# A change to a kernel

A Trainium2 kernel in raw Bass. Each change is traced through the code before it is run; then its result is given, and at the end why.

## The inputs

From the reference program:

~~~python
D_MODEL = 1024
BATCH = 1
SEQ = 256
DEPTH = 1
A_HEADS = 8
A_HEAD_DIM = 64
A_WIDTH = A_HEADS * A_HEAD_DIM
MOBA_BLOCK = 256
MOBA_TOPK = 3
MOBA_Q_CHUNK = 32
REL_BUCKETS = 32
REL_MAX_DIST = 128
B_HEADS = 8
B_HEAD_DIM = 64
B_WIDTH = B_HEADS * B_HEAD_DIM
DECAY_LORA = 64
AAA_LORA = 64
GATE_LORA = 160
GN_EPS = 64e-5
COL_A = 3 * A_WIDTH
COL_B = 3 * B_WIDTH + DECAY_LORA + AAA_LORA + GATE_LORA
COL_G = 2 * D_MODEL
TOTAL_IN = COL_A + COL_B + COL_G
PEER_HEADS = 8
PEER_NKEYS = 128
PEER_EXPERTS = PEER_NKEYS * PEER_NKEYS
PEER_TOPK = 16
PEER_QDIM = 256
PEER_HALF = PEER_QDIM // 2
PEER_CHUNK = 128
RMS_EPS = 1e-6
NEG = -1e30
kernel_name = 'moba_rwkv7_peer_hybrid'
_drawn_inputs = setup_inputs
def setup_inputs(seed: int = 0) -> dict:
    key = jax.random.key(seed)
    ks = jax.random.split(key, 26)
    f32 = jnp.float32
    L = DEPTH
    def nrm(k, shape, scale):
        return jax.random.normal(k, shape, f32) * scale
    ratio = jnp.arange(B_WIDTH, dtype=f32) / (B_WIDTH - 1)
    return {
        'x': nrm(ks[0], (BATCH, SEQ, D_MODEL), 1.0),
        'norm1_g': 1.0 + nrm(ks[1], (L, D_MODEL), 0.02),
        'w_in': nrm(ks[2], (L, D_MODEL, TOTAL_IN), D_MODEL ** -0.5),
        'rwkv_mu': jax.random.uniform(ks[3], (L, COL_B), f32),
        'w0': (-6.5 + 5.0 * ratio ** 0.85)[None, :] + nrm(ks[4], (L, B_WIDTH), 0.1),
        'w_lora_up': nrm(ks[5], (L, DECAY_LORA, B_WIDTH), 0.1),
        'a0': nrm(ks[6], (L, B_WIDTH), 0.1),
        'a_lora_up': nrm(ks[7], (L, AAA_LORA, B_WIDTH), AAA_LORA ** -0.5),
        'g_lora_up': nrm(ks[8], (L, GATE_LORA, B_WIDTH), GATE_LORA ** -0.5),
        'k_k': 0.85 + nrm(ks[9], (L, B_WIDTH), 0.05),
        'k_a': 1.0 + nrm(ks[10], (L, B_WIDTH), 0.05),
        'r_k': nrm(ks[11], (L, B_HEADS, B_HEAD_DIM), 0.1),
        'lnx_g': 1.0 + nrm(ks[12], (L, B_WIDTH), 0.02),
        'lnx_b': nrm(ks[13], (L, B_WIDTH), 0.02),
        'w_proj_a': nrm(ks[14], (L, A_WIDTH, D_MODEL), A_WIDTH ** -0.5),
        'w_proj_b': nrm(ks[15], (L, B_WIDTH, D_MODEL), B_WIDTH ** -0.5),
        'w_out': nrm(ks[16], (L, D_MODEL, D_MODEL), D_MODEL ** -0.5),
        'norm2_g': 1.0 + nrm(ks[17], (L, D_MODEL), 0.02),
        'peer_wq': nrm(ks[18], (L, D_MODEL, PEER_HEADS * PEER_QDIM), D_MODEL ** -0.5),
        'peer_subkeys': nrm(ks[19], (L, PEER_HEADS, 2, PEER_NKEYS, PEER_HALF), PEER_HALF ** -0.5),
        'peer_u': nrm(ks[20], (L, PEER_EXPERTS, D_MODEL), D_MODEL ** -0.5),
        'peer_v': nrm(ks[21], (L, PEER_EXPERTS, D_MODEL), 0.5),
        'rel_bias': nrm(ks[22], (A_HEADS, REL_BUCKETS), 0.5),
        'normf_g': 1.0 + nrm(ks[23], (D_MODEL,), 0.02),
    }
def setup_inputs(seed=0):
    import zlib
    import numpy as np
    out = dict(_drawn_inputs(seed))
    spreads = {}
    factors = {'lnx_g': 2.976, 'lnx_b': 2.873, 'normf_g': 2.902}
    for name, (base, spread) in spreads.items():
        noise = np.random.default_rng([zlib.crc32(name.encode()), seed]).standard_normal(out[name].shape)
        drawn = base * np.exp(spread * noise) if base else spread * noise
        out[name] = jnp.asarray(drawn.astype(out[name].dtype))
    for name, factor in factors.items():
        out[name] = (out[name] * factor).astype(out[name].dtype)
    return out
~~~

## The kernel

This version passes the check below. Parts that the changes do not touch are left out, as marked.

~~~python
import math
from contextlib import ExitStack
import concourse.bass as bass
from concourse import mybir
F32 = mybir.dt.float32
F32R = mybir.dt.float32r
F16 = mybir.dt.float16
U32 = mybir.dt.uint32
ALU = mybir.AluOpType
ACT = mybir.ActivationFunctionType
AX_X = mybir.AxisListType.X
P = 128
T = 256
NT = T // P
D = 1024
KT = D // P
HEADS = 8
HD = 64
W = HEADS * HD
CT = W // P
LORA = 64
GLORA = 160
NMIX = 15
NB_GATE = 16
MIX_AT = [0, 1, 2, 3, 4, 5, 6, 7, 8, 9, 11, 13, 15, 16, 17]
GATE_AT = [10, 12, 14] + list(range(30, 43))
U_QKV = 18
ACT_IN = 2 * CT + NB_GATE
U_PROJ = NMIX + ACT_IN + CT
LO_FIRST = 1
PLAIN_UNITS = 6
NKEYS = 128
TOPK = 16
LO_QUERY = 3
RMS_EPS = 1e-6
GN_EPS = 64e-5
NEG = -1e30
LOWEST = -3.0e38
RAW = 4
HALF = NKEYS // 2
PICKS_AT = 12
GATE_UNIT = 2.0 ** 14
V_N1, V_N2 = 0, 8
V_W0, V_A0, V_KK, V_KA, V_RK, V_LG, V_LB = 16, 20, 24, 28, 32, 36, 40
V_MU = 44
NVEC = V_MU + NMIX
V_KEEP = NVEC
C_ID, C_CEN, C_BLK, C_IOTA, C_M4, C_NM1, C_LV = 0, 128, 256, 384, 512, 1280, 1536
LEVELS = [2, 4, 8, 16, 32, 64]
NCONST = C_LV + 128 * len(LEVELS)
def block_program(nc, x_t, w_in, w_proj, w_out, w_q, u_t, v_t, vecs, gain_row, lora_wa, lora_g, rel_bias_t, bucket_onehot,
                  consts, subkeys_t, out):
    with ExitStack() as ctx:
        def sb(name, shape, dt=F32):
            return ctx.enter_context(nc.sbuf_tensor(name, shape, dt))
        def sem(name):
            return ctx.enter_context(nc.semaphore(name))
        arena_at = -(-nc.sbuf_base // 32) * 32
        arena = sb("arena", [P, P * T])
        xT = sb("xT", [P, KT, T])
        xh = sb("xh", [P, KT, T], F32R)
        xl = sb("xl", [P, KT, T], F32R)
# ... lines 63 to 80 left out
        small = sb("small", [P, 96])
# ... lines 82 to 84 left out
        PS = ctx.enter_context(nc.psum_tensor("PS", [P, 8, 512], F32))
        bias_dram = nc.dram_tensor("bias_rows", [HEADS, 512], F32, kind="Internal").ap()
# ... lines 87 to 94 left out
        def area(a, n, *shape):
            v = arena[:, a:a + n]
            if len(shape) == 2:
                return v.rearrange("p (a b) -> p a b", b=shape[1])
            if len(shape) == 3:
                return v.rearrange("p (a b c) -> p a b c", b=shape[1], c=shape[2])
            return v
        early_gates = nc.alloc_sbuf_tensor_at("early_gates", [P, 4, T], F32, offset=early_at)
        late_gates = area(0, 6 * T, 6, T)
        def gate(m):
            if m < 4:
                return early_gates[:, m, :]
            if m < 7:
                return con[:, (C_M4 + T, C_M4 + 2 * T, C_NM1)[m - 4]:][:, 0:T]
            return area(3072 + T * (m - 7), T) if m < 10 else late_gates[:, m - 10, :]
        oh = nc.alloc_sbuf_tensor_at("oh", [P, KT, T], F32R, offset=arena_at + 4 * 4096)
        ol = nc.alloc_sbuf_tensor_at("ol", [P, KT, T], F32R, offset=arena_at + 4 * 6144)
        R0 = 8192
        ones, x_rms, x_root_sb = i1T[:, 0:P], gT[:], i2T[:]
        warm = nc.alloc_sbuf_tensor_at("warm", [P, T], F32R, offset=early_at + 12 * T)
        uh = nc.alloc_sbuf_tensor_at("uh", [P, KT, T], F32R, offset=arena_at + 4 * (R0 + 4096))
        ul = nc.alloc_sbuf_tensor_at("ul", [P, KT, T], F32R, offset=arena_at + 4 * (R0 + 6144))
        sq = area(R0 + 10240, 2048, KT, T)
        xn = area(R0 + 15360, 2048, KT, T)
        normed = (sq, xn)
        qA, kA = area(3072, 1024, CT, T), area(4096, 1024, CT, T)
        Sb = area(0, 3072, HEADS, 384)
        vtokA = area(5120, 1024, NT, W)
        PT2 = area(7168, 1024, HEADS, P)
        PT01 = hot[:].rearrange("p a b c d -> p (a b c d)").rearrange("p (h k) -> p h k", h=HEADS)
        mixw, mixg = area(R0 + 21504, 256, 1, T), area(R0 + 21760, 512, 2, T)
        kB, vB, rB = area(R0 + 16384, 1024, CT, T), area(R0 + 17408, 1024, CT, T), area(R0 + 18432, 1024, CT, T)
        mix = [mixw[:, 0, :]] + [kB[:, c, :] for c in range(CT)] + [mixg[:, c, :] for c in range(2)]
        mix += [rB[:, c, :] for c in range(CT)] + [vB[:, c, :] for c in range(CT)]
        rowsb = area(R0 + 1024, 512)
        relb = area(R0 + 1536, 8)
        lwa = area(R0 + 22528, 512)
# ... lines 132 to 134 left out
        def slot(n):
            return area(R0 + 1024 * n, 1024, CT, T)
        gB, bonus, bh, kh, vtok = slot(0), slot(1), slot(4), slot(5), area(R0 + 6144, 1024, NT, W)
        KR = area(R0 + 2048, 2048, CT, 2, T)
# ... lines 139 to 141 left out
        Lz = area(R0 + 10240, CT * 257, CT, 257)
# ... lines 143 to 145 left out
        grow = PS[:, 4:6, :].rearrange("p b (c t) -> p (b c) t", c=2)
# ... lines 147 to 151 left out
        WT = area(R0 + 18432, 1024, 8, P)
        VT = [area(R0 + 19456, 1024, 8, P), area(R0 + 20480, 1024, 8, P)]
# ... lines 154 to 156 left out
        ST = area(R0 + 24064, 512, 2, CT, HD)
# ... lines 158 to 163 left out
        S = area(22528, 4096, 2, 16, P)
# ... lines 165 to 176 left out
        def query_reversed(a):
            return a.rearrange("p (n t) -> p n t", t=P)[:, :, ::-1]
        def crossing(a, n):
            if n == HD:
                return a[:, :, HD:P]
            return a.rearrange("p a (j b) -> p (a j) b", b=4 * n)[:, :, n:3 * n]
        def staying(a, n):
            if n == HD:
                return a[:, :, 0:HD]
            return a.rearrange("p a (j k n) -> p (a j) k n", k=4, n=n)[:, :, 0::3, :]
        def pairs(q):
            return slice(2 * q, 2 * q + 2)
        def turn(a):
            return a.rearrange("p c (n t) -> p c n t", t=P)
        def columns(a, m):
            return a[..., ::-1] if chunk_head(m)[1] else a
        def bcast4(a):
            return con[:, a:a + P].unsqueeze(1).to_broadcast([P, 4, P])
# ... lines 195 to 210 left out
        sq_made, ss_made, rms_ps, scaled = sem("sq_made"), sem("ss_made"), sem("rms_spread"), sem("scaled")
        xh_made, xl_dve, xl_pool = sem("xh_made"), sem("xl_made_by_vector"), sem("xl_made_by_gpsimd")
# ... lines 213 to 225 left out
        mid_made, e_made, kk_sq, g_lor_ps = sem("mid_made"), sem("e_made"), sem("kk_sq"), sem("lora_g_ps")
# ... lines 227 to 253 left out
        U_OUT = U_PROJ + KT
        U_Q = U_OUT + KT
        U_U = U_Q + 2 * HEADS
        U_V = U_U + NKEYS
        def unit_bank(g):
            if g in MIX_AT:
                return MIX_AT.index(g) % 3
            if g == 30:
                return 5
            return g % 2 if g >= U_QKV else 3
        def copied(g):
            return 2 + g + 1 - len([u for u in MIX_AT + list(range(26, 30)) if u <= g])
        block = ctx.enter_context(nc.Block())
        @block.sync
        def _(sp):
            def load(src, j):
                sp.dma_start(raw[:, j, :], src).then_inc(landed[j], 16)
            for q in (0, 2, 3):
                sp.dma_start(xT[:, 2 * q:2 * q + 2, :], x_t[:, 2 * q:2 * q + 2, :]).then_inc(x_in[q], 16)
            for j in range(RAW):
                load(w_in[j], j)
# ... lines 275 to 323 left out
        def _(pe):
            mm = nc.tensor.matmul
            LO_POOL_IN = U_Q - LO_FIRST + LO_QUERY
            LO_DVE_Q = LO_FIRST - LO_QUERY - U_Q
            LO_DVE_V = LO_FIRST + 2 * HEADS - LO_QUERY - (U_V + 2)
            LO_POOL_V = LO_POOL_IN + NKEYS
            def splits_ready(g, lo_sem, lo_count):
                pe.wait_ge(hi_made, g + 1)
                pe.wait_ge(lo_sem, lo_count)
            def product(ps, s, mh, ml, k0=0, k1=KT, tile_ready=None):
                for k in range(k0, k1):
                    if tile_ready:
                        tile_ready(k)
                    c = slice(P * k, P * k + P)
                    mm(ps, hi[:, s, c], mh[:, k, :], start=(k == k0), stop=False)
                    mm(ps, hi[:, s, c], ml[:, k, :], start=False, stop=False)
                    last = mm(ps, lo[:, s, c], mh[:, k, :], start=False, stop=(k == k1 - 1))
                return last
            def spread_rms(bank):
                pe.wait_ge(root_made, 1)
                for t in range(NT):
                    last = mm(PS[:, bank, P * t:P * t + P], rms[:, t:t + 1].to_broadcast([P, P]), ident, start=True,
                              stop=True)
                last.then_inc(rms_ps, 1)
            def low_part_made(n):
                def wait(k):
                    if n == 0:
                        pe.wait_ge(xl_dve, k + 1)
                    elif k < XL_POOL:
                        pe.wait_ge(xl_pool, k + 1)
                    else:
                        pe.wait_ge(xl_dve, KT + k - XL_POOL + 1)
                return wait
            pe.sem_inc(act_evac, 2)
# ... lines 358 to 385 left out
            def in_unit(g, tile_ready=None):
                splits_ready(g, lo_pool, g + 1 - LO_FIRST)
                before = [p for p in range(g) if unit_bank(p) == unit_bank(g) and p not in range(26, 30)]
                if before and before[-1] in MIX_AT:
                    pe.wait_ge(mix_made, MIX_AT.index(before[-1]) + 1)
                elif before:
                    pe.wait_ge(act_evac, copied(before[-1]))
                if g < PLAIN_UNITS:
                    product(PS[:, unit_bank(g), 0:T], g % 4, uh, ul).then_inc(unit_done, 1)
                else:
                    product(PS[:, unit_bank(g), 0:T], g % 4, xh, xl, tile_ready=tile_ready).then_inc(unit_done, 1)
            def units(*gs):
                for g in gs:
                    in_unit(g)
            pe.wait_ge(lora_in, 80)
            pe.wait_ge(dve_step, REL_ROW)
            mm(PS[0:8, 3, :], relb[0:33, 0:8], bonehot[0:33, :], start=True, stop=True).then_inc(rows_ps, 1)
            units(3, 4)
            pe.wait_ge(lor_act, 1)
            pe.wait_ge(rows_sb, 1)
            for c in range(CT):
                col, o = slice(P * c, P * c + P), slice(T * (c % 2), T * (c % 2) + T)
                b = 3 + 2 * (c // 2)
                mm(PS[:, b, o], lwa[0:LORA, col], mixw[0:LORA, 0, :], start=True, stop=True)
                last = mm(PS[:, b + 1, o], lwa[LORA:P, col], mixw[LORA:P, 0, :], start=True, stop=True)
                if c % 2:
                    last.then_inc(lor_ps, 1)
            units(5)
            in_unit(6, low_part_made(0))
            def head_sums(banks, src, done):
                for c in range(CT):
                    last = mm(PS[:, banks[c // 2], T * (c % 2):T * (c % 2) + T], blk, src[:, c, :], start=True,
                              stop=True)
                    if c % 2:
                        last.then_inc(done, 1)
# ... lines 421 to 483 left out
            def flip(q):
                for i in range(2):
                    last = nc.tensor.transpose(PS[:, q, P * i:P * i + P], WT[:, 2 * q + i, :], ident)
                last.then_inc(flip_ps, 1)
# ... lines 488 to 512 left out
            def p_turned(*heads):
                pe.wait_ge(vA_sb, 2)
                for h in heads:
                    pe.wait_ge(p_made, 2 * h + 2)
                    if h >= 2:
                        pe.wait_ge(pt_sb, 2 * (h - 1))
                    for n in range(3):
                        last = nc.tensor.transpose(PS[:, 6 + h % 2, P * n:P * n + P], Sb[:, h, P * n:P * n + P], ident)
                    last.then_inc(pt_ps, 1)
# ... lines 522 to 591 left out
            for g in range(U_OUT, U_Q):
# ... lines 593 to 598 left out
                product(PS[:, OUT_BANKS[k % 4], 0:T], g % 4, xh, xl,
                        tile_ready=(lambda k: pe.wait_ge(y_made, k + 1)) if k == 0 else None).then_inc(unit_done, 1)
            def query_unit(i, j, tile_ready=None, first=False):
                if first and j == 0:
                    splits_ready(U_Q, lo_dve, LO_FIRST + 1)
                elif first:
                    splits_ready(U_Q + j, lo_pool, U_Q - LO_FIRST + j)
                else:
                    splits_ready(4 * i + (U_Q + j), lo_dve, 4 * i + (U_Q + j + 1 + LO_DVE_Q))
                pe.wait_ge(act_evac, 4 * i + (ACT_IN + j + 1))
                product(PS[:, j % 2, 0:T], (U_Q + j) % 4, oh, ol, tile_ready=tile_ready).then_inc(unit_done, 1)
# ... lines 610 to 635 left out
            def expert_unit(i, j, tile_ready=None):
                splits_ready(4 * i + (U_U + j), lo_pool, 4 * i + (LO_POOL_IN + j + 1))
                product(PS[:, U_BANKS[j], 0:T], (U_U + j) % 4, xh, xl, tile_ready=tile_ready).then_inc(unit_done, 1)
            def gated_unit(i, j):
                n = 4 * i + (j - HALF)
                expert_unit(i, j)
                pe.wait_ge(hot_made, n + 1)
                pe.wait_ge(low_made, n + 1)
                pe.wait_ge(gates_used, n + 1)
                for k in range(4):
                    o = PS[:, 2 + j % 2, P * k:P * k + P]
                    mm(o, oh1[:, j % 2, k, :], oh2[:, j % 2, k, :], start=True, stop=False)
                    last = mm(o, oh1_low[:, j % 2, k, :], oh2[:, j % 2, k, :], start=False, stop=True)
                last.then_inc(hot_ps, 1)
# ... lines 650 to 678 left out
            def residual(n):
                for b in (2 * n, 2 * n + 1):
                    for k in range(4):
                        mm(PS[:, b, P * k:P * k + P], xT[:, 4 * (b % 2) + k, P * n:P * n + P], ident, start=(k == 0),
                           stop=False, skip_group_check=True)
            def accumulate(j, b, last=False):
                w, o = (U_V + j) % 4, PS[:, b, :]
                t = slice(P * (b // 2), P * (b // 2) + P)
                c = slice(512 * (b % 2), 512 * (b % 2) + 512)
                mm(o, gh[:, j, t], hi[:, w, c], start=False, stop=False, skip_group_check=True)
                mm(o, gl[:, j, t], hi[:, w, c], start=False, stop=False, skip_group_check=True)
                return mm(o, gh[:, j, t], lo[:, w, c], start=False, stop=last, skip_group_check=True)
            def operands_ready(i, j):
                splits_ready(4 * i + (U_V + j), lo_dve, 4 * i + (U_V + j + 1 + LO_DVE_V))
                pe.wait_ge(gh_made, 4 * i + (j + 1))
                pe.wait_ge(gl_made, 4 * i + (j + 1))
            def whole_unit(i, j):
                operands_ready(i, j)
                for b in range(4):
                    last = accumulate(j, b)
                last.then_inc(unit_done, 1)
# ... lines 700 to 728 left out
        @block.scalar
        def _(act):
            def make_hi(G, j):
                act.wait_ge(landed[j], 16 * G + 16)
                nc.scalar.copy(hi[:, j, :], raw[:, j, :]).then_inc(hi_made, 1)
            def hi_ahead(base, i, j):
                make_hi(i + (base + j + 2) // 4, (base + j + 2) % 4)
            def rms_root():
                act.wait_ge(inv_made, 1)
                nc.scalar.activation(rms[:, 0:2], rms[:, 0:2], ACT.Sqrt).then_inc(root_made, 1)
            def operand_high(n, k0=0, k1=KT):
                for k in range(k0, k1):
                    act.wait_ge(scaled, KT * n + k + 1)
                    nc.scalar.copy(xh[:, k, :], normed[n][:, k, :]).then_inc(xh_made, 1)
            nc.scalar.dma_start(vec[:, 0:NVEC], vecs).then_inc(vec_in, 16)
            nc.scalar.dma_start(xT[:, 2:4, :], x_t[:, 2:4, :]).then_inc(x_in[1], 16)
            nc.scalar.preload_act_table(ACT.Sqrt)
            act.wait_ge(vec_in, 16)
            for q in range(4):
                act.wait_ge(x_in[q], 16)
                for k in (2 * q, 2 * q + 1):
                    nc.scalar.activation(uh[:, k, :], xT[:, k, :], ACT.Copy, scale=vec[:, V_N1 + k:V_N1 + k + 1]
                                         ).then_inc(uh_made, 1)
            make_hi(0, 0)
            act.wait_ge(ss_ps, 1)
            act.wait_ge(eps_made, 2)
            nc.scalar.activation(x_root_sb, PS[:, 7, 0:T], ACT.Sqrt, scale=1.0 / D, bias=rms_eps).then_inc(x_root, 1)
            for j in range(1, RAW):
                make_hi(0, j)
            act.wait_ge(x_rms_made, 1)
            nc.scalar.copy(PS[:, 7, 0:T], x_rms).then_inc(x_inv_made, 1)
            def finished(g):
                if g >= 2:
                    if g != MIX_AT[10]:
                        hi_ahead(g, 0, 0)
                if g < PLAIN_UNITS:
                    act.wait_ge(unit_scaled, g + 1)
                else:
                    act.wait_ge(unit_done, g + 1)
                return PS[:, unit_bank(g), 0:T]
            def mix_evac(*gs):
                for i in gs:
                    nc.scalar.activation(mix[i], finished(MIX_AT[i]), ACT.Copy, scale=vec[:, V_KEEP + i:V_KEEP + i + 1]
                                         ).then_inc(mix_half, 1)
            def evac(*gs):
                for g in gs:
                    c = (g - U_QKV) % CT
                    if g < U_QKV + CT:
                        nc.scalar.copy(query_reversed(qA[:, c, :]), finished(g).rearrange("p (n t) -> p n t", t=P)
                                       ).then_inc(act_evac, 1)
                    else:
                        nc.scalar.copy(kA[:, c, :], finished(g)).then_inc(act_evac, 1)
            def gate_evac(*gs):
                for g in gs:
                    nc.scalar.activation(gate(GATE_AT.index(g)), finished(g), ACT.Sigmoid).then_inc(act_evac, 1)
            def gate_copy(*gs):
                for g in gs:
                    nc.scalar.copy(gate(GATE_AT.index(g)), finished(g)).then_inc(act_evac, 1)
            act.wait_ge(keep_made, 1)
            mix_evac(0)
# ... lines 789 to 795 left out
            act.wait_ge(rows_ps, 1)
            nc.scalar.copy(rowsb[0:HEADS, :], PS[0:HEADS, 3, :]).then_inc(rows_sb, 1)
            mix_evac(3, 4)
            for c2 in range(2):
                act.wait_ge(lor_ps, c2 + 1)
                for dst, v0, b in ((lw, V_W0, 3), (aB, V_A0, 4)):
                    for c in (2 * c2, 2 * c2 + 1):
                        nc.scalar.activation(dst[:, c, :], PS[:, b + 2 * c2, T * (c % 2):T * (c % 2) + T], ACT.Sigmoid,
                                             bias=vec[:, v0 + c:v0 + c + 1]).then_inc(lor_sb, 1)
            mix_evac(5, 6)
            act.wait_ge(mix_made, 7)
# ... lines 807 to 810 left out
                nc.scalar.activation(PS[:, KK_BANKS[b], :], PS[:, KK_BANKS[b], :], ACT.Sqrt).then_inc(kk_root, 1)
            mix_evac(7, 8)
            for b in range(2):
                act.wait_ge(g_lor_ps, b + 1)
                nc.scalar.copy(gB[:, 2 * b:2 * b + 2, :].rearrange("p a b -> p (a b)"), PS[:, 4 + b, :]).then_inc(lor_g, 1)
            mix_evac(9)
            gate_copy(10)
            decay = math.exp(-0.5)
            hi_ahead(MIX_AT[10], 0, 0)
            act.wait_ge(mid_made, 1)
            act.wait_ge(lor_g, 2)
            nc.scalar.activation(fall_0, fall_0, ACT.Exp, scale=decay).then_inc(e_made, 1)
            for c in range(CT):
                for n in range(NT):
                    m, t = 40 + 2 * c + n, slice(P * n, P * n + P)
                    nc.scalar.activation(grow[:, c, t], Lz[:, c, P * n + 1:P * n + P + 1], ACT.Exp, bias=small[:, m:m + 1],
                                         scale=decay).then_inc(e_made, 1)
            mix_evac(10)
            gate_copy(12)
            mix_evac(11)
            act.wait_ge(kk_made, 1)
            for c in range(CT):
                for n in range(NT):
                    m = 32 + 2 * c + n
                    nc.scalar.activation(fall[:, c, n, :], Lz[:, c, P * n + 1:P * n + P + 1], ACT.Exp,
                                         bias=small[:, m:m + 1], scale=-decay).then_inc(e_made, 1)
            gate_copy(14)
            mix_evac(12, 13)
            nc.scalar.activation(small[:, 48:52], small[:, 52:56], ACT.Exp, scale=decay).then_inc(e_made, 1)
            mix_evac(14)
            evac(18, 19, 20, 21)
            for n, dst in enumerate((vtok[:, 0, :], vtok[:, 1, :], tokk, tokb)):
                act.wait_ge(tok_ps, n + 1)
                nc.scalar.copy(dst, PS[:, (6, 7, 2, 3)[n], :]).then_inc(tok_sb, 1)
            evac(*range(22, 26))
            for g in range(26, 30):
                hi_ahead(g, 0, 0)
            act.wait_ge(unit_done, 30)
            for n in range(NT):
                nc.scalar.copy(vtokA[:, n, :], PS[:, 2 + n, :]).then_inc(vA_sb, 1)
            gate_copy(30)
            def exponential(h, n):
                act.wait_ge(sc_max, n + 1)
                a, b = (0, P) if n == 0 else (P, P + T)
                nc.scalar.activation(Sb[:, h, a:b], Sb[:, h, a:b], ACT.Exp, bias=small[:, 8 * n + h:8 * n + h + 1],
                                     accum_out=small[:, 16 + 8 * n + h:17 + 8 * n + h]).then_inc(sc_exp, 1)
            for n in range(4 * len(LEVELS)):
                act.wait_ge(flip_ps, n + 1)
                q = n % 4
                nc.scalar.copy(W8[:, 2 * q:2 * q + 2, :].rearrange("p a b -> p (a b)"), PS[:, q, 0:T]).then_inc(flip_sb, 1)
                if 4 <= n < 20 and q == 3:
                    for e in range(n - 7, n - 3):
                        exponential(e % HEADS, e // HEADS)
            def normalise(*heads):
                act.wait_ge(sum_inv, 1)
                for h in heads:
                    for n, a, b in ((0, 0, P), (1, P, P + T)):
                        nc.scalar.activation(Sb[:, h, a:b], Sb[:, h, a:b], ACT.Copy,
                                             scale=small[:, 16 + 8 * n + h:17 + 8 * n + h]).then_inc(p_made, 1)
            def p_columns(*heads):
                for h in heads:
                    act.wait_ge(pt_ps, h + 1)
                    nc.scalar.copy(PT01[:, h, :], PS[:, 6 + h % 2, 0:T]).then_inc(pt_sb, 1)
                    nc.scalar.copy(PT2[:, h, :], PS[:, 6 + h % 2, T:T + P]).then_inc(pt_sb, 1)
            nc.scalar.preload_act_table(ACT.Sigmoid)
            normalise(0, 1)
# ... lines 877 to 897 left out
            for b in range(2):
                act.wait_ge(var_ps, b + 1)
                nc.scalar.activation(rstd[:, 2 * b:2 * b + 2, :].rearrange("p a b -> p (a b)"), PS[:, 4 + b, :], ACT.Sqrt,
                                     scale=1.0 / HD, bias=gn_eps).then_inc(gn_root, 1)
            def output_high(b):
                act.wait_ge(on_made, b + 1)
                nc.scalar.copy(oh[:, 4 + 2 * b:6 + 2 * b, :].rearrange("p a b -> p (a b)"), PS[:, 6 + b, :]
                               ).then_inc(oh_made, 1)
# ... lines 906 to 912 left out
            for g in range(U_PROJ, U_OUT):
# ... lines 914 to 916 left out
                act.wait_ge(ysum_made, k + 1)
                nc.scalar.copy(xh[:, k, :], PS[:, PROJ_BANKS[k % 4], 0:T]).then_inc(yh_made, 1)
            for g in range(U_OUT, U_Q):
                k = g - U_OUT
                hi_ahead(g, 0, 0)
                h = PS[:, OUT_BANKS[k % 4], 0:T]
                act.wait_ge(h_made, k + 1)
                nc.scalar.activation(oh[:, k, :], h, ACT.Copy, scale=vec[:, V_N2 + k:V_N2 + k + 1]).then_inc(qh_made, 1)
                nc.scalar.copy(xT[:, k, :], h).then_inc(h_kept, 1)
            def query_evac(i, j):
                hi_ahead(U_Q, i, j)
                act.wait_ge(unit_done, 4 * i + (U_Q + j + 1))
                nc.scalar.copy(qT[:, 4 * i + j, :], PS[:, j % 2, 0:T]).then_inc(act_evac, 1)
            nc.scalar.preload_act_table(ACT.Sqrt)
            for j in range(4):
# ... lines 932 to 941 left out
            act.wait_ge(xl_pool, XL_POOL)
            act.wait_ge(xl_dve, 2 * KT - XL_POOL)
            for m in range(8):
                act.wait_ge(score_ps, m + 1)
                nc.scalar.activation(S[:, m // 4, 4 * (m % 4):4 * (m % 4) + 4, :].rearrange("p a b -> p (a b)"),
                                     PS[:, 4 + m % 4, :], ACT.Copy, scale=rms[:, m // 4:m // 4 + 1]).then_inc(score_sb, 1)
            nc.scalar.preload_act_table(ACT.Gelu)
            with act.Fori(0, PICKS_AT) as i:
# ... lines 950 to 954 left out
            act.wait_ge(shift_made, 2)
            nc.scalar.activation(bvs, bvs, ACT.Exp).then_inc(exp_made, 1)
            nc.scalar.preload_act_table(ACT.Gelu)
            for j in range(4):
# ... lines 959 to 967 left out
            def low_one_hots(i, j):
                n = 4 * i + j
                act.wait_ge(hot_made, n + 1)
                for k in range(4):
                    last = nc.scalar.activation(oh1_low[:, j % 2, k, :], oh1[:, j % 2, k, :], ACT.Copy,
                                                scale=gt[:, bass.ds(16 * i + (4 * j + k), 1)])
                last.then_inc(low_made, 1)
            def second_half_gelu(i, j):
                hi_ahead(U_U + HALF, i, j)
                act.wait_ge(unit_done, 4 * i + (U_U + HALF + j + 1))
                h = PS[:, U_BANKS[j], 0:T]
                nc.scalar.activation(h, h, ACT.Gelu).then_inc(act_evac, 1)
# ... lines 980 to 989 left out
            def make_gh(i, j):
                act.wait_ge(unit_done, 4 * i + (U_V + j - 3))
                nc.scalar.copy(gh[:, j % 4, :], coef[:, 4 * i + j, :]).then_inc(gh_made, 1)
            act.wait_ge(gates_used, HALF + 2)
            make_gh(0, 0)
# ... lines 995 to 1004 left out
            def squares(b):
                act.wait_ge(acc_done, b + 1)
                nc.scalar.activation(sq.rearrange("p a b -> p (a b)")[:, 512 * b:512 * b + 512], PS[:, b, :], ACT.Square,
                                     accum_out=rms[:, b:b + 1]).then_inc(fin_sq, 1)
            def root(n):
                act.wait_ge(fin_inv, n + 1)
                nc.scalar.activation(rms[:, 3 * n:3 * n + 1], rms[:, 3 * n:3 * n + 1], ACT.Sqrt).then_inc(fin_root, 1)
# ... lines 1012 to 1018 left out
            act.wait_ge(gained, 1)
            nc.scalar.activation(result[:, 1, 0:512], PS[:, 2, :], ACT.Copy, scale=rms[:, 3:4]).then_inc(fin_act, 1)
            act.wait_ge(fin_act, 1)
            nc.scalar.dma_start(out_tiles[1, :, 0:512], result[:, 1, 0:512]).then_inc(stored, 16)
        @block.gpsimd
        def _(pool):
            def make_lo(base, i, j):
                pool.wait_ge(hi_made, 4 * i + (base + j + 1))
                w = (base + j) % 4
                nc.gpsimd.tensor_tensor(lo[:, w, :], raw[:, w, :], hi[:, w, :].bitcast(F32),
                                        ALU.subtract).then_inc(lo_pool, 1)
            def operand_low():
                for k in range(XL_POOL):
                    pool.wait_ge(xh_made, KT + k + 1)
                    nc.gpsimd.tensor_tensor(xl[:, k, :], xn[:, k, :], xh[:, k, :].bitcast(F32),
                                            ALU.subtract).then_inc(xl_pool, 1)
# ... lines 1035 to 1056 left out
        def _(dve):
            steps = [0]
            def link(ins):
                steps[0] += 1
                ins.then_inc(dve_step, 1)
                dve.wait_ge(dve_step, steps[0])
            V = nc.vector
            def make_lo(base, i, j):
                w = (base + j) % 4
                dve.wait_ge(hi_made, 4 * i + (base + j + 1))
                V.tensor_tensor(lo[:, w, :], raw[:, w, :], hi[:, w, :].bitcast(F32),
                                ALU.subtract).then_inc(lo_dve, 1)
            def per_channel(a):
                return vec[:, a:a + 1]
            def rms_inverse(dst, src, inv):
                link(V.tensor_scalar(dst, src, 1.0 / D, RMS_EPS, ALU.mult, ALU.add))
                V.reciprocal(dst, dst).then_inc(inv, 1)
            def rms_scale(n, gain, bank, k0=0, k1=KT):
                if n:
                    dve.wait_ge(rms_ps, 1)
                for k in range(k0, k1):
                    V.scalar_tensor_tensor(out=normed[n][:, k, :], in0=xT[:, k, :], scalar=per_channel(gain + k),
                                           in1=PS[:, bank, 0:T], op0=ALU.mult, op1=ALU.mult).then_inc(scaled, 1)
            def operand_low(n, k0, k1):
                for k in range(k0, k1):
                    dve.wait_ge(xh_made, KT * n + k + 1)
                    V.tensor_tensor(xl[:, k, :], normed[n][:, k, :], xh[:, k, :].bitcast(F32),
                                    ALU.subtract).then_inc(xl_dve, 1)
            V.memset(warm[:].bitcast(F32), 1.0).then_inc(ones_made, 1)
            V.memset(ones, 1.0).then_inc(ones_made, 1)
            V.memset(lg1, 0.0).then_inc(dve_step, 1)
            V.memset(relb[0:64, :], NEG).then_inc(dve_step, 1)
            steps[0] += 2
            V.memset(gn_eps, GN_EPS).then_inc(eps_made, 1)
            V.memset(rms_eps, RMS_EPS).then_inc(eps_made, 1)
            def square_x(q):
                dve.wait_ge(x_in[q], 16)
                x2 = xT[:, 2 * q:2 * q + 2, :]
                V.tensor_tensor(sq[:, 2 * q:2 * q + 2, :], x2, x2, ALU.mult).then_inc(sq_dve, 1)
            def split_low(*ks):
                for k in ks:
                    dve.wait_ge(uh_made, k + 1)
                    V.scalar_tensor_tensor(out=ul[:, k, :], in0=xT[:, k, :], scalar=per_channel(V_N1 + k),
                                           in1=uh[:, k, :].bitcast(F32), op0=ALU.mult, op1=ALU.subtract).then_inc(ul_made, 1)
            square_x(0)
# ... lines 1102 to 1110 left out
            V.tensor_scalar(vec[:, V_KEEP:V_KEEP + NMIX], vec[:, V_MU:V_MU + NMIX], -1.0, 1.0, ALU.mult,
                            ALU.add).then_inc(keep_made, 1)
            def rescale(g):
                dve.wait_ge(unit_done, g + 1)
                V.tensor_tensor(PS[:, unit_bank(g), 0:T], PS[:, unit_bank(g), 0:T], x_rms, ALU.mult).then_inc(unit_scaled, 1)
            def mix_in(*gs):
                for g in gs:
                    if MIX_AT[g] < PLAIN_UNITS:
                        dve.wait_ge(unit_scaled, g + 1)
                    dve.wait_ge(mix_half, g + 1)
                    V.scalar_tensor_tensor(out=mix[g][:, 1:T], in0=PS[:, unit_bank(MIX_AT[g]), 0:T - 1], scalar=per_channel(V_MU + g),
                                           in1=mix[g][:, 1:T], op0=ALU.mult, op1=ALU.add).then_inc(mix_made, 1)
            dve.wait_ge(x_rms_made, 1)
            rescale(0)
            dve.wait_ge(x_inv_made, 1)
            rms_scale(0, V_N1, 7, 0, 2)
            mix_in(0)
            rms_scale(0, V_N1, 7, 2, 4)
            rescale(1)
            operand_low(0, 0, 2)
            rms_scale(0, V_N1, 7, 4, 8)
            mix_in(1)
            operand_low(0, 2, 4)
            rescale(2)
            operand_low(0, 4, 6)
            mix_in(2)
            operand_low(0, 6, 8)
            rescale(3)
            dve.wait_ge(xl_dve, KT)
            V.memset(scan_ones, 1.0)
            V.memset(Lz[:, :, 0:1], 0.0)
            mix_in(3)
            rescale(4)
            mix_in(4)
            rescale(5)
            dve.wait_ge(mix_made, 5)
            for c in range(CT):
                last = V.tensor_scalar(kk[:, c, :], kB[:, c, :], per_channel(V_KK + c), None, ALU.mult)
            link(last)
            V.tensor_tensor(tmp, kk, kk, ALU.mult).then_inc(kk_sq, 1)
            dve.wait_ge(const_in, 16)
            for c in range(CT):
                last = V.tensor_scalar(blk_rk[:, c, :], blk, per_channel(V_RK + c), None, ALU.mult)
            last.then_inc(blk_made, 1)
            mix_in(5, 6)
            def scan(*cs):
                for c in cs:
                    dve.wait_ge(lor_sb, 4 * (c // 2) + c % 2 + 1)
                    last = V.tensor_tensor_scan(Lz[:, c, 1:T + 1], scan_ones, lw[:, c, :], 0.0, ALU.mult, ALU.add)
                return last
# ... lines 1161 to 1186 left out
            V.tensor_tensor(rk, rB, k2, ALU.mult).then_inc(rkv_made, 1)
            dve.wait_ge(e_made, 1 + 2 * CT)
            V.tensor_tensor(kh, k2, grow, ALU.mult)
            mix_in(11)
# ... lines 1191 to 1193 left out
            mix_in(12)
            dve.wait_ge(e_made, 1 + 4 * CT)
            V.tensor_tensor(turn(KR[:, :, 0, :])[..., 1:P], fall[..., 0:P - 1], turn(kk)[..., 1:P], ALU.mult)
            V.tensor_tensor(KR[:, :, 0, 0:T:P], kk[:, :, 0:T:P], fall_0, ALU.mult)
# ... lines 1198 to 1218 left out
            def triangle(h):
                return mats[:, :, 2, :].rearrange("p (n h c) t -> p h n c t", n=2, h=2)[:, h]
            def chunks(a):
                return a.rearrange("p (n c) t -> p n c t", n=2)
            def bcast8(a):
                return con[:, a:a + P].unsqueeze(1).to_broadcast([P, 8, P])
# ... lines 1225 to 1237 left out
            dve.wait_ge(sc_sb, HEADS)
            V.tensor_reduce(small[:, 0:8], Sb[:, :, 0:P], AX_X, ALU.max, negate=True).then_inc(sc_max, 1)
            V.tensor_reduce(small[:, 8:16], Sb[:, :, P:P + T], AX_X, ALU.max, negate=True).then_inc(sc_max, 1)
            for lv, size in enumerate(LEVELS):
                across = con[:, C_LV + P * lv:C_LV + P * lv + P].unsqueeze(1).to_broadcast([P, 2, P])
# ... lines 1243 to 1255 left out
            dve.wait_ge(sc_exp, 16)
            V.reciprocal(small[:, 16:32], small[:, 16:32]).then_inc(sum_inv, 1)
            for n in range(NT):
                dve.wait_ge(g_ps, n + 1)
# ... lines 1260 to 1277 left out
            def half_bank(b):
                return PS[:, 6 + b, :].rearrange("p (a b) -> p a b", a=2)
# ... lines 1280 to 1302 left out
            def y_low(k):
                dve.wait_ge(yh_made, k + 1)
                V.tensor_tensor(xl[:, k, :], PS[:, PROJ_BANKS[k % 4], 0:T], xh[:, k, :].bitcast(F32),
                                ALU.subtract).then_inc(y_made, 1)
# ... lines 1307 to 1318 left out
            def query_low(k):
                dve.wait_ge(qh_made, k + 1)
                dve.wait_ge(h_kept, k + 1)
                V.scalar_tensor_tensor(out=ol[:, k, :], in0=PS[:, OUT_BANKS[k % 4], 0:T], scalar=per_channel(V_N2 + k),
                                       in1=oh[:, k, :].bitcast(F32), op0=ALU.mult, op1=ALU.subtract).then_inc(ql_made, 1)
            def square(k):
                h = PS[:, OUT_BANKS[k % 4], 0:T]
                dve.wait_ge(h_kept, k + 1)
                V.tensor_tensor(sq[:, k, :], h, xT[:, k, :], ALU.mult).then_inc(sq_made, 1)
            for k in range(KT):
                h = PS[:, OUT_BANKS[k % 4], 0:T]
                dve.wait_ge(unit_done, U_OUT + k + 1)
                V.tensor_tensor(h, xT[:, k, :], h, ALU.add).then_inc(h_made, 1)
                if k:
                    square(k - 1)
# ... lines 1334 to 1338 left out
            dve.wait_ge(sq_made, KT)
            V.tensor_reduce(gt[:], sq.rearrange("p k t -> p t k"), AX_X, ALU.add).then_inc(sums_made, 1)
            dve.wait_ge(ss_made, 1)
            rms_inverse(rms[:, 0:2], PS[:, 7, 0:2], inv_made)
# ... lines 1343 to 1353 left out
            for n in range(NT):
                def top16(values, vals, idx):
                    N = len(values)
# ... lines 1357 to 1397 left out
                b3 = bvs[:, n, :].rearrange("p (h k) -> p h k", k=TOPK)
                V.tensor_copy(small[:, 0:8].unsqueeze(2), b3[:, :, 0:1]).then_inc(dve_step, 1)
                steps[0] += 1
                dve.wait_ge(dve_step, steps[0])
# ... lines 1402 to 1423 left out
            def one_hots(i, j):
                dve.wait_ge(hot_ps, 4 * i + (j + 1))
                for k in range(4):
                    t = 16 * i + (4 * j + k)
                    V.tensor_scalar(oh1[:, j % 2, k, :], iota_ps, i1T[:, bass.ds(t, 1)], gT[:, bass.ds(t, 1)],
                                    ALU.is_equal, ALU.mult)
                V.tensor_tensor(oh2[:, j % 2], iota_ps.unsqueeze(1).to_broadcast([P, 4, P]),
                                i2T[:, bass.ds(16 * i + 4 * j, 4)].unsqueeze(2).to_broadcast([P, 4, P]),
                                ALU.is_equal).then_inc(hot_made, 1)
            def coefficients(i, j):
                n = 4 * i + j
                dve.wait_ge(hot_ps, n + 3)
                dve.wait_ge(coef_made, n + 2)
                c = coef[:, :, bass.ds(4 * n, 4)]
                V.scalar_tensor_tensor(out=c, in0=PS[:, 2 + j % 2, :].rearrange("p (t k) -> p k t", t=4),
                                       scalar=1.0 / GATE_UNIT, in1=c, op0=ALU.mult, op1=ALU.mult).then_inc(gates_used, 1)
                dve.wait_ge(act_evac, n + (2 + ACT_IN + 16 + HALF + 1))
                dve.wait_ge(gates_used, n + 3)
                c = coef[:, n + HALF, :]
                V.tensor_tensor(c, PS[:, U_BANKS[j], 0:T], c, ALU.mult).then_inc(coef_made, 1)
# ... lines 1444 to 1455 left out
            def make_gl(i, j):
                dve.wait_ge(gh_made, 4 * i + (j + 1))
                V.tensor_tensor(gl[:, j, :], coef[:, 4 * i + j, :], gh[:, j, :].bitcast(F32),
                                ALU.subtract).then_inc(gl_made, 1)
# ... lines 1460 to 1483 left out
            link(V.tensor_scalar(rms[:, 3:4], rms[:, 3:4], rms[:, 2:3], 1.0 / D, ALU.add, ALU.mult))
            V.reciprocal(rms[:, 3:4], rms[:, 3:4]).then_inc(fin_inv, 1)
            dve.wait_ge(fin_root, 2)
            V.scalar_tensor_tensor(out=result[:, 1, 512:D], in0=PS[:, 3, :], scalar=rms[:, 3:4], in1=gain_all[:, 512:D],
                                   op0=ALU.mult, op1=ALU.mult).then_inc(fin_sb, 1)
XL_POOL = 5
KK_BANKS = [6, 7]
S_BANKS = [6, 7, 4]
U_BANKS = [0, 1, 4, 5]
PROJ_BANKS = [6, 7, 0, 1]
OUT_BANKS = [2, 3, 4, 5]
REL_ROW = 2
BIAS_OUT, BIAS_IN = 5, 8
MAT_ORDER = [8 * n + 4 * h + c for n in range(2) for c in range(4) for h in range(2)]
def chunk_head(m):
    return m // 8, HD * (m % 8 // 4), m % 4
def shape_constants(np):
    r = np.arange(P)
    c = np.zeros((P, NCONST), np.float32)
    c[:, C_ID:C_ID + P] = np.eye(P)
    c[:, C_CEN:C_CEN + P] = np.eye(P) - (r[:, None] // HD == r[None, :] // HD) / HD
    c[:, C_BLK:C_BLK + P] = r[:, None] // HD == r[None, :] // HD
    c[:, C_IOTA:C_IOTA + P] = r[None, :]
    strict, incl = r[None, :] > r[:, None], r[None, :] >= r[:, None]
    for n, m in enumerate((strict, incl, strict[:, ::-1], incl[:, ::-1], strict.T, incl.T)):
        c[:, C_M4 + P * n:C_M4 + P * n + P] = m
    def lower_left(n):
        t, s = r[:, None], r[None, :]
        return (t // (2 * n) == s // (2 * n)) & (t // n % 2 == 1) & (s // n % 2 == 0)
# ... lines 1513 to 1529 left out
def kernel(**inputs):
# ... lines 1531 to 1535 left out
    def units(w):
        n = w.shape[1] // P
        return _np.ascontiguousarray(w.reshape(KT, P, n, P).transpose(2, 1, 0, 3)).reshape(n, P, D)
    def cols(a):
        return a.reshape(-1, P).T
# ... lines 1541 to 1577 left out
    for name, a in arrays.items():
        a = _np.ascontiguousarray(a)
        sent[f"in_{name}"] = a
        args.append(nc.dram_tensor(f"in_{name}", a.shape, _mybir.dt.from_np(a.dtype), kind="ExternalInput").ap())
    args.append(nc.dram_tensor("out_0", (T, D), F32, kind="ExternalOutput").ap())
# ... lines 1583 to 1586 left out
~~~

## The check

Each version is built for the chip and then run in the instruction-level simulator with its race detector on. The run must end, and the outputs must be finite and agree with the reference within bounds. A version can fail by a data race, a semaphore race, a deadlock, NaN or inf, wrong values, a read of memory that it has not written, or a refusal by the build. The simulator fills memory that was never written with NaN and refuses most reads of bytes that still belong to an earlier tile.

## Change 1, to the kernel above

~~~diff
--- before.py
+++ after.py
@@ -116,7 +116,8 @@
         ul = nc.alloc_sbuf_tensor_at("ul", [P, KT, T], F32R, offset=arena_at + 4 * (R0 + 6144))
         sq = area(R0 + 10240, 2048, KT, T)
         xn = area(R0 + 15360, 2048, KT, T)
-        normed = (sq, xn)
+        def normed(n, k):
+            return xn[:, k, :] if n else PS[:, 4 + k // 2 % 3, T * (k % 2):T * (k % 2) + T]
         qA, kA = area(3072, 1024, CT, T), area(4096, 1024, CT, T)
         Sb = area(0, 3072, HEADS, 384)
         vtokA = area(5120, 1024, NT, W)
@@ -403,6 +404,7 @@
             units(3, 4)
             pe.wait_ge(lor_act, 1)
             pe.wait_ge(rows_sb, 1)
+            pe.wait_ge(xl_dve, KT)
             for c in range(CT):
                 col, o = slice(P * c, P * c + P), slice(T * (c % 2), T * (c % 2) + T)
                 b = 3 + 2 * (c // 2)
@@ -739,7 +741,7 @@
             def operand_high(n, k0=0, k1=KT):
                 for k in range(k0, k1):
                     act.wait_ge(scaled, KT * n + k + 1)
-                    nc.scalar.copy(xh[:, k, :], normed[n][:, k, :]).then_inc(xh_made, 1)
+                    nc.scalar.copy(xh[:, k, :], normed(n, k)).then_inc(xh_made, 1)
             nc.scalar.dma_start(vec[:, 0:NVEC], vecs).then_inc(vec_in, 16)
             nc.scalar.dma_start(xT[:, 2:4, :], x_t[:, 2:4, :]).then_inc(x_in[1], 16)
             nc.scalar.preload_act_table(ACT.Sqrt)
@@ -759,7 +761,7 @@
             nc.scalar.copy(PS[:, 7, 0:T], x_rms).then_inc(x_inv_made, 1)
             def finished(g):
                 if g >= 2:
-                    if g != MIX_AT[10]:
+                    if g not in (MIX_AT[10], 12):
                         hi_ahead(g, 0, 0)
                 if g < PLAIN_UNITS:
                     act.wait_ge(unit_scaled, g + 1)
@@ -820,12 +822,16 @@
             act.wait_ge(mid_made, 1)
             act.wait_ge(lor_g, 2)
             nc.scalar.activation(fall_0, fall_0, ACT.Exp, scale=decay).then_inc(e_made, 1)
-            for c in range(CT):
-                for n in range(NT):
-                    m, t = 40 + 2 * c + n, slice(P * n, P * n + P)
-                    nc.scalar.activation(grow[:, c, t], Lz[:, c, P * n + 1:P * n + P + 1], ACT.Exp, bias=small[:, m:m + 1],
-                                         scale=decay).then_inc(e_made, 1)
+            def growing(*cs):
+                for c in cs:
+                    for n in range(NT):
+                        m, t = 40 + 2 * c + n, slice(P * n, P * n + P)
+                        nc.scalar.activation(grow[:, c, t], Lz[:, c, P * n + 1:P * n + P + 1], ACT.Exp,
+                                             bias=small[:, m:m + 1], scale=decay).then_inc(e_made, 1)
+            growing(0, 1)
             mix_evac(10)
+            hi_ahead(12, 0, 0)
+            growing(2, 3)
             gate_copy(12)
             mix_evac(11)
             act.wait_ge(kk_made, 1)
@@ -1075,12 +1081,12 @@
                 if n:
                     dve.wait_ge(rms_ps, 1)
                 for k in range(k0, k1):
-                    V.scalar_tensor_tensor(out=normed[n][:, k, :], in0=xT[:, k, :], scalar=per_channel(gain + k),
+                    V.scalar_tensor_tensor(out=normed(n, k), in0=xT[:, k, :], scalar=per_channel(gain + k),
                                            in1=PS[:, bank, 0:T], op0=ALU.mult, op1=ALU.mult).then_inc(scaled, 1)
             def operand_low(n, k0, k1):
                 for k in range(k0, k1):
                     dve.wait_ge(xh_made, KT * n + k + 1)
-                    V.tensor_tensor(xl[:, k, :], normed[n][:, k, :], xh[:, k, :].bitcast(F32),
+                    V.tensor_tensor(xl[:, k, :], normed(n, k), xh[:, k, :].bitcast(F32),
                                     ALU.subtract).then_inc(xl_dve, 1)
             V.memset(warm[:].bitcast(F32), 1.0).then_inc(ones_made, 1)
             V.memset(ones, 1.0).then_inc(ones_made, 1)
@@ -1128,15 +1134,16 @@
             rms_scale(0, V_N1, 7, 2, 4)
             rescale(1)
             operand_low(0, 0, 2)
-            rms_scale(0, V_N1, 7, 4, 8)
             mix_in(1)
+            rescale(2)
+            rms_scale(0, V_N1, 7, 4, 6)
             operand_low(0, 2, 4)
-            rescale(2)
+            mix_in(2)
+            dve.wait_ge(xl_dve, 2)
+            rms_scale(0, V_N1, 7, 6, 8)
             operand_low(0, 4, 6)
-            mix_in(2)
+            rescale(3)
             operand_low(0, 6, 8)
-            rescale(3)
-            dve.wait_ge(xl_dve, KT)
             V.memset(scan_ones, 1.0)
             V.memset(Lz[:, :, 0:1], 0.0)
             mix_in(3)
@@ -1493,7 +1500,7 @@
 PROJ_BANKS = [6, 7, 0, 1]
 OUT_BANKS = [2, 3, 4, 5]
 REL_ROW = 2
-BIAS_OUT, BIAS_IN = 5, 8
+BIAS_OUT, BIAS_IN = 9, 12
 MAT_ORDER = [8 * n + 4 * h + c for n in range(2) for c in range(4) for h in range(2)]
 def chunk_head(m):
     return m // 8, HD * (m % 8 // 4), m % 4
~~~

### Trace

1. The hunks in order.
- `normed` becomes a function. For n=1 it is `xn`. For n=0 it is PSUM bank `4 + k//2 % 3`, half `k % 2`, replacing `sq`.
- PE gains `pe.wait_ge(xl_dve, KT)` before the lora matmuls (banks 3 to 6).
- `operand_high` on ACT reads `normed(n, k)`.
- `finished` skips `hi_ahead` for g=12 as well.
- `growing(0, 1)` and `growing(2, 3)` surround `mix_evac(10)`, with `hi_ahead(12, 0, 0)` by hand.
- `rms_scale` and `operand_low` on DVE use `normed(n, k)`.
- The DVE order around units 1 to 3 changes. A wait `xl_dve, 2` is added and the wait `xl_dve, KT` before the memsets goes.
- `BIAS_OUT, BIAS_IN` become 9, 12.

2. Address map of `normed(0, k)`: k=0,1 give bank 4, columns 0:256 and 256:512. k=2,3 give bank 5, k=4,5 bank 6, and k=6,7 bank 4 again. Each slice is 256 fp32 on 128 partitions, so two tiles of x share every bank and all quadrants.

3. Operand legality. `rms_scale` has `in0=xT` in SBUF and `in1=PS[:, 7, 0:T]` in PSUM, with F32 output into PSUM. `operand_low` has one PSUM input and `xh` in SBUF. Neither has two PSUM tensor inputs and the writes are 4-byte, so both are legal. For n=1 DVE and GpSimd still touch `xn` in SBUF, so Pool never meets PSUM.

4. Do the bytes exist before they are read? ACT waits `scaled >= k + 1`, and DVE `operand_low` waits `xh_made >= k + 1`, which follows that copy. Read after write is closed for every k.

5. Reuse of bank 4 at k=6. Its old half 0 is read by ACT (xh_made 1) and by `operand_low` k=0 (xl_dve 1); k=7 needs counts 2. `dve.wait_ge(xl_dve, 2)` comes after both, so the old bytes are finished with.

6. Lora matmuls on PE. For c=0,1 they write banks 3 and 4, and for c=2,3 banks 5 and 6. `pe.wait_ge(xl_dve, KT)` needs 8, reached after all low parts, which themselves need all eight ACT copies. Can DVE get there? `rescale(3)` needs unit_done 4, and `units(3, 4)` stands before the wait. Unit 3 needs mix_made 1 and unit 4 needs mix_made 2, both given by earlier DVE lines. No cycle is visible there. Later users of banks 6 and 7 for kk come after `kk_sq`, later still on DVE.

7. The removed `xl_dve, KT` wait. `Lz` starts at `R0 + 10240`, the start of `sq`. Formerly `operand_low` read `sq`, so the memset of `Lz[:, :, 0:1]` needed it. Now `sq` holds only the squares. Their sums pass through `ss_ps`, ACT's root and `x_rms_made`, which DVE waits for before `rescale(0)`. This chain closes the reuse; some of its links and `scan_ones`' address are left out.

8. The hi slots. `hi_ahead(12)` writes slot 14 % 4 = 2, last used by unit 10. It stands directly after `mix_evac(10)`, whose `finished(11)` waited for unit_done 12. `gate_copy(12)` then skips its own call, so make_hi order and counts stay 1 per unit. `e_made` still climbs by eight before the DVE wait for 9, since `growing(2, 3)` depends on no later DVE wait that is printed. `BIAS_OUT, BIAS_IN` are used on left-out sync lines and decide nothing here.

9. The new DVE order against ACT. `mix_in(1)` now precedes scaling of k=4, and `mix_in(2)` precedes k=6. ACT must evacuate mix 1 before copying k=4 and mix 2 before k=6. The `operand_high(0, ...)` calls lie in left-out lines, so a cycle can be neither shown nor excluded.

10. The question of banks rather than bytes. The Trainium skill's PSUM page states that two engines on one bank and quadrant at once raise `PSUM_COLLISION`, even at disjoint columns and even for two reads, and that a guard must go by bank × quadrant. First trip: DVE writes k=0 into bank 4 columns 0:256 and increments `scaled` to 1. ACT may then copy k=0 out of bank 4. DVE's next instruction is k=1, writing bank 4 columns 256:512. It has no wait: the loop in `rms_scale(0, V_N1, 7, 0, 2)` waits only `if n:`. Nothing holds ACT's read until `scaled` is 2, since its wait is `KT * n + k + 1` = 1.

11. Is ACT perhaps too busy to meet it? After `x_inv_made` it runs `mix_evac(0)`, roughly one 256-column operation, while DVE runs k=0 and then k=1. The copy of k=0 can begin during the write of k=1. Duration is no ordering in any case. Middle trip: k=4 and k=5 in bank 6 have the same pattern, and by then ACT may be waiting for exactly that count. Last trip: k=6 and k=7 in bank 4 repeat it.

12. The reads form a second pair. `operand_low` k=6 waits `xh_made >= 7` and reads bank 4 half 0, while ACT's copy for k=7 reads bank 4 half 1. No wait separates them. The added `xl_dve, 2` protects only bytes of k=0,1.

13. How do the surrounding lines treat such sharing? `query_low` waits `qh_made` for its data and also `h_kept`, although ACT's `h_kept` copy only reads the PSUM tile that `query_low` only reads. That wait keeps two readers out of one bank. Likewise `head_sums` increments `done` only at odd c, once per bank. The new two-tiles-per-bank handoff has no such guard, whereas `sq` in SBUF needed none. The finding stands: unordered ACT and DVE accesses to one PSUM bank.

14. Weighing. Byte dependencies, the lora banks, `Lz` and the hi slots close. A deadlock from the left-out ACT order stays only possible. The unguarded sharing of banks 4 and 6 follows from the printed waits, recurs at later pairs of k, and is met first at k=0 against k=1. The forecast is a PSUM bank conflict reported as a data race. The remaining doubt is whether the timing or the left-out ACT lines happen to keep every pair apart.

Verdict before the run: it fails with a data race (chance of passing: 27 in 100).

### Result

The version failed with a data race.

~~~text
PsumBankConflict: PSUM bank conflict (core 0): Activation READ(PS) and the earlier DVE WRITE(PS) both use PSUM bank 4, partitions 0-31, and nothing orders them: the earlier instruction is DVE instruction #24 and engine Activation is only synchronized with DVE instructions through #23.
Prior Instruction I-5219 : DVE TensorScalarPtr out=[dt.float32@PS_set+2304:[[4096, 128], [1, 256]]] in=[dt.float32@xT_set+256:[[2048, 128], [1, 256]], dt.float32@vec_set+1:[[74, 128], [1, 1]], dt.float32@PS_set+3584:[[4096, 128], [1, 256]]] op0=AluOpType.mult reverse0=False op1=AluOpType.mult reverse1=False apply_transpose=False is_tensor_scalar_addr=False is_scalar_tensor_tensor=True is_tensor_tensor_scan=False negate_second_output=False  update:S[scaled]++1
Current Instruction I-3881 : ACT TensorCopy wait:S[scaled]>=1 out=[dt.float32r@xh_set:[[2048, 128], [1, 256]]] in=[dt.float32@PS_set+2048:[[4096, 128], [1, 256]]]  update:S[xh_made]++1
~~~

## Trying a fix

Step 10 found this fault. DVE instruction #24, in=xT_set+256 and out=PS_set+2304, is k=1; ACT reads PS_set+2048, k=0, after S[scaled]>=1, so it is synchronized only through #23. Step 12's reads share the slip. Both waits must count the whole two-tile bank.

~~~diff
--- before.py
+++ after.py
@@ -741,5 +741,5 @@
             def operand_high(n, k0=0, k1=KT):
                 for k in range(k0, k1):
-                    act.wait_ge(scaled, KT * n + k + 1)
+                    act.wait_ge(scaled, KT * n + (k if n else k | 1) + 1)
                     nc.scalar.copy(xh[:, k, :], normed(n, k)).then_inc(xh_made, 1)
             nc.scalar.dma_start(vec[:, 0:NVEC], vecs).then_inc(vec_in, 16)
@@ -1086,5 +1086,5 @@
             def operand_low(n, k0, k1):
                 for k in range(k0, k1):
-                    dve.wait_ge(xh_made, KT * n + k + 1)
+                    dve.wait_ge(xh_made, KT * n + (k if n else k | 1) + 1)
                     V.tensor_tensor(xl[:, k, :], normed(n, k), xh[:, k, :].bitcast(F32),
                                     ALU.subtract).then_inc(xl_dve, 1)
~~~

ACT starts on a bank only after both DVE writes, and DVE reads it only after both ACT copies; the write of k=6 follows those reads. DVE scales and reads in aligned pairs, with no wait on ACT between the two writes of a pair, so the larger counts add no cycle there. For n=1 nothing changes. The left-out ACT order around `mix_evac(1)` and `mix_evac(2)` could still hide a deadlock, which is the main doubt. Chance of passing: 77 in 100.

The patched version passed the check.

The run confirms that waiting for both tiles of a bank removes the conflict, in the simulator; the patched version was not run on a chip. The patch cures the fault, and the tiles stay in PSUM. It gives up the overlap of ACT's copy with DVE's second write in a bank, and of DVE's low part with ACT's second copy. Neither hunk was run alone, so the run does not show that the check asks for the second. The printed lines show no other place to mend.

## Why change 1 failed

The rule that decides the case is in the message and on the Trainium skill's PSUM page: two engines that use one bank and quadrant must be ordered, whatever columns they touch. The kernel before the change kept these tiles in `sq`, in SBUF, where no bank rule applies, so a wait per tile was enough.

On a chip, accesses that overlap in time would do harm too: the page gives `PSUM_COLLISION`, status 1004, and wrong data in colliding reads.

The trace in hindsight. The forecast was right, and step 10 decided it.

Step 12's pair of reads at k=6 and k=7 follows from the waits, though the message does not name it. The printed waits leave the same pattern at k=0 and k=1. At the two pairs between, `mix_in(1)` and `mix_in(2)` wait on `mix_half` before the low parts, so whether it stands there depends on the left-out ACT order. The second hunk orders every pair.

Step 9 left a cycle open because the calls of `operand_high(0, ...)` are left out. The patched version keeps the changed DVE order and ends, which settles that doubt for the simulator. Steps 7 and 8 rested partly on left-out lines: some links of the chain in step 7, the address of `scan_ones` and the uses of `BIAS_OUT, BIAS_IN`, which are not printed. The pass of the patched version supports their closings.

To carry over. When a per-tile handoff between two engines moves from SBUF into PSUM with two tiles per bank, check that each access is ordered, before or after, with all of the other engine's accesses to that bank and quadrant, reads against reads included, and not only with those to its own tile.
